# A change to a kernel

A Trainium2 kernel in raw Bass. Each change is traced through the code before it is run; then its result is given, and at the end why.

## The inputs

From the reference program:

~~~python
D_MODEL = 2048
BATCH = 1
SEQ = 256
DEPTH = 2
HEAD_DIM = 128
N_HEADS = D_MODEL // HEAD_DIM
H_DIFF = N_HEADS // 4
H_FOX = (N_HEADS - H_DIFF) // 2
H_DIL = N_HEADS - H_FOX - H_DIFF
DIFF_QK_DIM = HEAD_DIM // 2
DIFF_V_DIM = HEAD_DIM
DIL_PATTERNS = ((128, 1), (512, 4), (2048, 16))
Q_BLOCK = 128
NUM_BUCKETS = 32
MAX_DISTANCE = 2048
D_FF = 4 * D_MODEL
N_MOD = 6
RMS_EPS = 1e-6
FOX_QKV = 3 * H_FOX * HEAD_DIM
DIL_QKV = 3 * H_DIL * HEAD_DIM
DIFF_QK = 4 * H_DIFF * DIFF_QK_DIM
DIFF_V = H_DIFF * DIFF_V_DIM
P_IN = FOX_QKV + H_FOX + DIL_QKV + DIFF_QK + DIFF_V
SPLIT_IDX = [FOX_QKV, FOX_QKV + H_FOX, FOX_QKV + H_FOX + DIL_QKV, FOX_QKV + H_FOX + DIL_QKV + DIFF_QK]
kernel_name = "hybrid_fox_dilated_diff_adaln"
_drawn_inputs = setup_inputs
def setup_inputs(seed: int = 0) -> dict:
    key = jax.random.key(seed)
    ks = jax.random.split(key, 18)
    f32 = jnp.float32
    nrm = lambda k, shape, s: jax.random.normal(k, shape, f32) * s
    return {
        "x": nrm(ks[0], (BATCH, SEQ, D_MODEL), 1.0),
        "c": nrm(ks[1], (BATCH, D_MODEL), 1.0),
        "w_ada": nrm(ks[2], (DEPTH, D_MODEL, N_MOD * D_MODEL), 0.5 * D_MODEL ** -0.5),
        "b_ada": nrm(ks[3], (DEPTH, N_MOD * D_MODEL), 0.02),
        "norm1_g": 1.0 + nrm(ks[4], (DEPTH, D_MODEL), 0.05),
        "w_in": nrm(ks[5], (DEPTH, D_MODEL, P_IN), D_MODEL ** -0.5),
        "b_forget": 2.0 + nrm(ks[6], (DEPTH, H_FOX), 0.5),
        "lambda_q1": nrm(ks[7], (DEPTH, DIFF_QK_DIM), 0.1),
        "lambda_k1": nrm(ks[8], (DEPTH, DIFF_QK_DIM), 0.1),
        "lambda_q2": nrm(ks[9], (DEPTH, DIFF_QK_DIM), 0.1),
        "lambda_k2": nrm(ks[10], (DEPTH, DIFF_QK_DIM), 0.1),
        "diff_subln_g": 1.0 + nrm(ks[11], (DEPTH, DIFF_V_DIM), 0.05),
        "w_out": nrm(ks[12], (DEPTH, D_MODEL, D_MODEL), D_MODEL ** -0.5),
        "norm2_g": 1.0 + nrm(ks[13], (DEPTH, D_MODEL), 0.05),
        "w_mlp1": nrm(ks[14], (DEPTH, D_MODEL, D_FF), D_MODEL ** -0.5),
        "w_mlp2": nrm(ks[15], (DEPTH, D_FF, D_MODEL), D_FF ** -0.5),
        "rel_table": nrm(ks[16], (NUM_BUCKETS, H_DIL + H_DIFF), 0.5),
        "final_norm_g": 1.0 + nrm(ks[17], (D_MODEL,), 0.05),
    }
def setup_inputs(seed=0):
    import zlib
    import numpy as np
    out = dict(_drawn_inputs(seed))
    spreads = {}
    factors = {'lambda_q1': 3.587,
     'lambda_k1': 5.643,
     'lambda_q2': 8.0,
     'lambda_k2': 7.144,
     'diff_subln_g': 4.45}
    for name, (base, spread) in spreads.items():
        noise = np.random.default_rng([zlib.crc32(name.encode()), seed]).standard_normal(out[name].shape)
        drawn = base * np.exp(spread * noise) if base else spread * noise
        out[name] = __import__('jax').numpy.asarray(drawn.astype(out[name].dtype))
    for name, factor in factors.items():
        out[name] = (out[name] * factor).astype(out[name].dtype)
    return out
~~~

## The kernel

This version passes the check below. Parts that the changes do not touch are left out, as marked.

~~~python
from contextlib import ExitStack
import math
import numpy as np
import concourse.bass as bass
from concourse import mybir
F32 = mybir.dt.float32
F32R = mybir.dt.float32r
ALU = mybir.AluOpType
ACT = mybir.ActivationFunctionType
AX_X = mybir.AxisListType.X
P = 128
D = 2048
S = 256
DEPTH = 2
TB = S // P
KT = D // P
HD = 128
H_FOX, H_DIL, H_DIFF = 6, 6, 4
DQK = 64
# ... lines 20 to 23 left out
TOP = 3e38
NB = H_DIL + H_DIFF
NUM_BUCKETS, MAX_DISTANCE = 32, 2048
N = 512
CH = 8
RING = 4
GROUPS = 48
FF0 = 16
PART = 1024
PAIRS = 8
COL_FOX = 0
COL_F = 3 * H_FOX * HD
# ... lines 36 to 41 stand in the diff
TILES_11 = [1] * 6 + [0] * 2
TILES_OUT = [1] * 10 + [0] * 6 + [1] * 8 + [2] * 4 + [0] * 4
TILES_GATE2, TILES_NEXT = [1, 0, 1, 0] + [0] * 4, [1] * 4 + [0] * 4
START_TILES = 64
OWN_TILES = 128
PARTS = (START_TILES + OWN_TILES) // 16 * DEPTH
OUT_ORDER = ([(j, k) for j in (0, 1) for k in range(6)] + [(j, k) for j in (0, 1) for k in (6, 7)]
             + [(j, k) for j in (2, 3) for k in range(CH)])
# ... lines 50 to 75 left out
def trunk(nc, x, c, w_ada, b_ada, norm1_g, w_in, b_forget, lambda_q1, lambda_k1, lambda_q2, lambda_k2,
          diff_subln_g, w_out, norm2_g, w_mlp1, w_mlp2, rel_table, final_norm_g,
          hot, kinds, causal, tri, ident, flip, out):
    with ExitStack() as ctx:
# ... lines 80 to 84 left out
        x_res = sb("x_res", [P, TB, D])
        h_hi, h_lo = sb("h_hi", [P, KT, S], F32R), sb("h_lo", [P, KT, S], F32R)
# ... lines 87 to 104 left out
        ssq, ssum, msq, rstd = sb("ssq", [P, TB, 2]), sb("ssum", [P, TB]), sb("msq", [P, TB]), sb("rstd", [P, TB])
# ... lines 106 to 110 left out
        ps = ctx.enter_context(nc.psum_tensor("ps", [P, 8, 512], F32))
# ... lines 112 to 124 left out
        xn = area[:, 4096:6144].rearrange("p (b t n) -> p b t n", b=2, t=TB)
        h32 = area[:, 6144:7168].rearrange("p (b n) -> p b n", b=2)
# ... lines 127 to 144 left out
        mod_out = sem("mod_out")
# ... lines 146 to 150 left out
        stat_sum, stat_ms, stat_rstd = sem("stat_sum"), sem("stat_ms"), sem("stat_rstd")
        gsc_done = sem("gsc_done")
        xn_done = sem("xn_done")
        xt_done = sem("xt_done")
        h32_done, h_rounded, h_split = sem("h32_done"), sem("h_rounded"), sem("h_split")
# ... lines 156 to 171 left out
        bias_mm, dist_mm, dist_out, dist_saved, flipped_in, bias_out, lam_dot, lam_exp, lam_diff, lam_done = (sem(k) for k in (
# ... lines 173 to 179 left out
        def chunk_no(l, g):
            return CH * (GROUPS * l + g)
        W_IN_GROUPS, DVE_GROUPS, GATED_GROUPS = 12, 20, 12
# ... lines 183 to 186 left out
        def _(sp):
            def load_chunk(q, s, sources):
                sp.wait_ge(w_split, q + 1)
                for lo, width, src in sources:
                    sp.dma_start(w_raw[:, s, :, lo:lo + width], src).then_inc(w_landed[s], 32 // len(sources))
            def load_tile(layer, t, k, col):
# ... lines 193 to 205 stand in the diff
            sp.dma_start(rows_sb[48:80, :], norm2_g.rearrange("l (k p) -> (l k) p", p=P)).then_inc(s_rows, 16)
            sp.dma_start(ident_sb[:], ident).then_inc(s_rows, 16)
            for t in range(4):
                load_tile(0, t, t, 0)
# ... lines 210 to 215 left out
            for n, v in enumerate((lambda_q1, lambda_k1, lambda_q2, lambda_k2)):
                for l in range(DEPTH):
                    sp.dma_start(lam_sb[:, n, l, :], v[l:l + 1, :].to_broadcast([P, DQK])).then_inc(s_lam, 16)
            for l in range(DEPTH):
                sp.dma_start(sub_raw[:, l:l + 1], diff_subln_g[l].rearrange("(p a) -> p a", a=1)).then_inc(s_small, 16)
                for t in range(TB):
                    sp.dma_start(bf[:, l, t, :], b_forget[l:l + 1, :].to_broadcast([P, H_FOX])).then_inc(s_small, 16)
# ... lines 223 to 228 stand in the diff
                    sp.dma_start(scratch, by_dist).then_inc(dist_saved, 16)
                if t == 16:
                    sp.wait_ge(dist_saved, 16)
                    sp.dma_start(flipped, blocks).then_inc(flipped_in, 16)
            for l in range(DEPTH):
                wi = w_in[l].rearrange("(k p) n -> p k n", p=P)
# ... lines 235 to 265 stand in the diff
                    for n in range(sum(tiles_c[:s + 4]), sum(tiles_c[:s + 5])):
                        tile_c(n)
                for first in (0, 2):
                    counts = TILES_NEXT if first else TILES_GATE2
                    counts = [0] * 8 if first and l == DEPTH - 1 else counts
                    with sp.Fori(0, 2) as i:
                        def tile_e(n):
                            if first:
# ... lines 274 to 284 left out
            for n in range(4 * TB):
                t, j = n % TB, n // TB
                sp.wait_ge(y_final, n + 1)
                sp.dma_start(out[0, t * P:(t + 1) * P, N * j:N * j + N], x_res[:, t, N * j:N * j + N]).then_inc(s_out, 16)
            sp.wait_ge(s_out, 16 * 4 * TB)
        @block.gpsimd
        def _(pool):
            pool.sem_inc(w_split, RING)
            pool.sem_inc(w_used, RING)
# ... lines 294 to 300 left out
            def start_part(n, slot, free, layer, col):
# ... lines 302 to 305 left out
                pool.wait_ge(acc_zeroed, n + 1)
                pool.dma_start(ada_acc[0:1, slot, :], b_ada[layer:layer + 1, bass.ds(col, PART)]).then_inc(acc_bias[slot], 16)
            def inv_rms(n):
                pool.wait_ge(stat_ms, n + 1)
# ... lines 310 to 322 stand in the diff
                start_part(n0 + 5, 1, n0 + 4, l, 4 * D + PART)
                for a in range(2):
                    pool.wait_ge(yms_done, 2 * l + a + 1)
                    pool.tensor_tensor(yrs[:], yms[:], half_neg[:], ALU.pow).then_inc(yrs_done, 1)
                inv_rms(2 * l + 1)
                pool.wait_ge(h_split, 8 * (2 * l + 2))
                pool.memset(mlp_acc, 0.0).then_inc(acc_clear, 1)
                with pool.Fori(0, 2) as i:
                    start_part(n0 + 6 + i, 0, n0 + 6 + i, l, 5 * D + PART * i)
# ... lines 332 to 337 left out
        def _(act):
            def round_chunk(q, s, turn):
                act.wait_ge(w_landed[s], 32 * turn)
                act.wait_ge(w_used, q + 1)
                act.activation(w_hi[:, s], w_raw[:, s], ACT.Copy).then_inc(w_rounded, 1)
            def group(l, g, side, take_out, last=False):
                turn = 2 * GROUPS * l + 2 * g
                for n in range(4 if last else CH):
                    if n == 7:
                        take_out()
                    round_chunk(CH * GROUPS * l + CH * g + (n + 4), n % RING, turn + (2 + n // RING))
                    if n in side:
                        side[n]()
                if last:
                    take_out()
            def mod_column(n, dst):
                act.wait_ge(mod_summed, n + 1)
                act.activation(dst, ps[:, B_M, 0:8], ACT.Copy).then_inc(mod_out, 1)
            def mod_row(n, col):
                act.wait_ge(mod_summed, n + 1)
                act.activation(gate[:, bass.ds(col, N)], ps[:, B_Y, :], ACT.Copy)
                act.activation(gate[:, bass.ds(col + N, N)], ps[:, B_M, :], ACT.Copy).then_inc(mod_out, 1)
            def qkv_out(l, g, slot, bank):
                act.wait_ge(w_used, RING + CH * GROUPS * l + CH * g + CH)
                act.activation(qkv[:, slot, 0, :], ps[:, bank, :], ACT.Copy)
                act.activation(qkv[:, slot, 1, :], ps[:, bank + 1, :], ACT.Copy).then_inc(out_act, 1)
# ... lines 364 to 367 left out
            def exps(pair, maps):
                act.wait_ge(z_done, pair + 1)
                for m in range(maps):
                    for b in range(TB):
                        r = z[:, m, P * b:P + 2 * P * b]
                        last = act.activation(r, r, ACT.Exp, scale=-1.0, bias=low[:, 2 * m + b:2 * m + b + 1],
                                              accum_out=den[:, 2 * m + b:2 * m + b + 1])
                last.then_inc(exp_done, 1)
            def p_copy(pair):
                act.wait_ge(p_turned, pair + 1)
                act.activation(p_t[:, 0, :], ps[:, B_T, 0:384], ACT.Copy)
                act.activation(p_t[:, 1, :], ps[:, B_T + 1, 0:384], ACT.Copy).then_inc(p_copied, 1)
# ... lines 380 to 383 left out
            def y_squares(pair):
                act.wait_ge(y_done, pair + 1)
                for m in range(4):
                    last = act.activation(y32[:, m * P:(m + 1) * P], ps[:, B_Y, m * P:(m + 1) * P], ACT.Square,
                                          accum_out=yss[:, m:m + 1])
                last.then_inc(ysq_done, 1)
# ... lines 390 to 394 left out
            def squares_ahead(n, groups):
                act.wait_ge(out_dve, groups)
                for t in range(TB):
                    if t:
                        act.wait_ge(sq_done, 4 * n + 1)
                    act.activation(squares[0], x_res[:, t, 0:3 * N], ACT.Square, accum_out=ssq[:, t, 0:1]).then_inc(sq_done, 1)
            def squares_rest(n, firsts, groups):
                for t in range(TB):
# ... lines 403 to 407 left out
                    act.activation(squares[1], x_res[:, t, 3 * N:D], ACT.Square, accum_out=ssq[:, t, 1:2]).then_inc(sq_done, 1)
            def build_h(n):
                act.wait_ge(gsc_done, n + 1)
                for u in range(8):
                    act.wait_ge(xt_done, 8 * n + u + 1)
                    if u >= 2:
# ... lines 414 to 420 stand in the diff
                    act.activation(h_hi[:, 2 * u:2 * u + 2, :], h32[:, u % 2, :].rearrange("p (a n) -> p a n", a=2),
                                   ACT.Copy).then_inc(h_rounded, 1)
            act.wait_ge(rows_turned, 1)
            act.activation(cols[:], ps[:, B_T, 0:80], ACT.Copy).then_inc(cols_done, 1)
# ... lines 425 to 427 left out
            act.activation(by_dist, ps[0:NB, 0, 0:383], ACT.Copy).then_inc(dist_out, 1)
            for h in range(0, NB, 2):
                act.wait_ge(bias_mm, h // 2 + 1)
                act.activation(bias[:, h:h + 2, :], ps[:, h // 2 % 4, :].rearrange("p (a n) -> p a n", a=2), ACT.Copy)\
                   .then_inc(bias_out, 1)
            act.wait_ge(s_x, 32)
            act.wait_ge(fill_done, 1)
            for t in range(TB):
# ... lines 436 to 444 stand in the diff
                    squares_ahead(2 * l, DVE_GROUPS * l - 1)
                    squares_rest(2 * l, GATED_GROUPS * l, DVE_GROUPS * l)
                build_h(2 * l)
                def round_forget():
                    act.wait_ge(wf_landed, 16 * (l + 1))
                    act.activation(wf_hi[:], wf_raw[:], ACT.Copy).then_inc(wf_rounded, 1)
                def log_forget():
                    act.wait_ge(f_x, l + 1)
                    act.activation(fa[:], fx[:], ACT.Abs).then_inc(f_a, 1)
                    act.wait_ge(f_a, l + 1)
# ... lines 455 to 461 stand in the diff
                group(l, 1, {3: forget_copy, 5: lambda: mod_row(n0, 0)}, lambda: qkv_out(l, 1, 1, PAIR_T))
                with act.Fori(0, 3) as i:
                    def mixer(pair, k):
                        return {0: lambda: qk_copy(pair, HD ** -0.5), 1: lambda: exps(pair, 2),
                                3: lambda: p_copy(pair), 4: lambda: y_round(pair, k)}
                    group(l, 3 * i + 2, mixer(2 * i + pair0, 2 * i), lambda: qkv_out(l, 3 * i + 2, 2, PAIR_B))
                    group(l, 3 * i + 3, mixer(2 * i + (pair0 + 1), 2 * i + H_FOX), lambda: qkv_out(l, 3 * i + 3, 0, PAIR_A))
                    mods2 = mods[:, 1].rearrange("p a k -> p (a k)")
                    group(l, 3 * i + 4, {5: lambda: mod_column(i + (n0 + 1), mods2[:, bass.ds(8 * i, 8)])},
                          lambda: qkv_out(l, 3 * i + 4, 1, PAIR_T))
# ... lines 472 to 476 left out
                side = {0: lambda: qk_copy(pair, DQK ** -0.5), 2: lambda: exps(pair, 4), 5: lambda: p_copy(pair),
# ... lines 478 to 486 left out
                def quarter(first, i):
                    f = i + (4 * l + first)
                    for j in range(8):
                        def squared():
                            for b in range(2):
# ... lines 492 to 494 left out
                                act.activation(u32[:, b, :], ps[:, B_T + b, :], ACT.Square).then_inc(u32_done, 1)
# ... lines 496 to 499 left out
                        def relu():
                            act.wait_ge(w_used, 8 * CH * i + (RING + chunk_no(l, FF0) + 8 * CH * first + CH * (j + 1)))
                            bank = PAIR_A if j % 2 == 0 else PAIR_B
                            act.activation(u_tok[:, 0, :], ps[:, bank, :], ACT.Relu)
                            act.activation(u_tok[:, 1, :], ps[:, bank + 1, :], ACT.Relu).then_inc(relu_done, 1)
# ... lines 505 to 524 left out
        def _(dve):
            def split_chunk(q, s):
                dve.wait_ge(w_rounded, q + 1)
                dve.tensor_tensor(w_lo[:, s], w_raw[:, s], w_hi[:, s].bitcast(F32), ALU.subtract).then_inc(w_split, 1)
# ... lines 529 to 535 left out
            def group(l, g, counts, tile, side, take_out, last=False):
                for n in range(4 if last else CH):
                    if n == 7:
                        take_out()
                    split_chunk(CH * GROUPS * l + CH * g + (n + 4), n % RING)
                    for m in range(sum(counts[:n]), sum(counts[:n + 1])):
                        tile(m)
                    if n in side:
                        side[n]()
                if last:
                    take_out()
# ... lines 547 to 568 left out
            def diff_weights(l, pair, n):
# ... lines 570 to 572 left out
                dve.tensor_scalar(rlam[:], rden[:, 4:8], neglam[:, l:l + 1], None, ALU.mult).then_inc(rlam_done, 1)
                for m in range(2):
                    for b in range(TB):
                        r = z[:, m, P * b:P + 2 * P * b]
                        last = dve.tensor_scalar(r, r, rden[:, 2 * m + b:2 * m + b + 1], None, ALU.mult)
                last.then_inc(first_scaled, 1)
                dve.wait_ge(rlam_done, n + 1)
                dve.wait_ge(first_scaled, n + 1)
                for m in range(2):
                    for b in range(TB):
                        at = slice(P * b, P + 2 * P * b)
                        last = dve.scalar_tensor_tensor(out=z[:, m, at], in0=z[:, 2 + m, at],
                                                        scalar=rlam[:, 2 * m + b:2 * m + b + 1], in1=z[:, m, at],
                                                        op0=ALU.mult, op1=ALU.add)
                last.then_inc(p_done, 1)
            def y_split(pair, k):
                dve.wait_ge(y_hi, pair + 1)
                dve.tensor_tensor(u_lo[:, bass.ds(k, 2), :], ps[:, B_Y, :].rearrange("p (a n) -> p a n", a=2),
                                  u_hi[:, bass.ds(k, 2), :].bitcast(F32), ALU.subtract).then_inc(y_lo, 1)
            def y_norm(n):
                dve.wait_ge(ysq_done, n + 1)
                dve.tensor_scalar(yms[:], yss[:], 1.0 / HD, EPS, ALU.mult, ALU.add).then_inc(yms_done, 1)
                dve.wait_ge(yrs_done, n + 1)
                for m in range(4):
                    last = dve.tensor_scalar(y32[:, m * P:(m + 1) * P], ps[:, B_Y, m * P:(m + 1) * P], yrs[:, m:m + 1],
                                             None, ALU.mult)
                last.then_inc(yn_done, 1)
            def y_split_diff(pair, k):
                dve.wait_ge(y_hi, pair + 1)
                dve.tensor_tensor(u_lo[:, k:k + 2, :], y32.rearrange("p (a n) -> p a n", a=2),
                                  u_hi[:, k:k + 2, :].bitcast(F32), ALU.subtract).then_inc(y_lo, 1)
            def add_gated(d, gated_before, used, bank, col):
                dve.wait_ge(w_used, RING + used)
                if not (isinstance(d, int) and d == 0):
                    dve.wait_ge(out_dve, d)
                for t in range(TB):
                    dve.tensor_tensor(gated[:, t, :], ps[:, bank + t, :], gate[:, col:col + N], ALU.mult)\
                       .then_inc(gated_done, 1)
                for t in range(TB):
                    dve.wait_ge(gated_done, 2 * gated_before + t + 1)
                    dve.tensor_tensor(x_res[:, t, col:col + N], x_res[:, t, col:col + N], gated[:, t, :], ALU.add)\
                       .then_inc((x_first, out_dve)[t], 1)
            def norm_stats(n):
                dve.wait_ge(sq_done, 4 * n + 4)
# ... lines 617 to 649 stand in the diff
                    last = dve.tensor_tensor_reduce(lam_junk[:, 2 * a + l], lam_sb[:, 2 * a, l], lam_sb[:, 2 * a + 1, l],
                                                    1.0, 0.0, ALU.mult, ALU.add, lam_s[:, 2 * a + l:2 * a + l + 1])
            last.then_inc(lam_dot, 1)
            dve.wait_ge(lam_exp, 1)
            dve.tensor_tensor(lam_d[:], lam_e[:, 2:4], lam_e[:, 0:2], ALU.subtract).then_inc(lam_diff, 1)
            dve.wait_ge(lam_diff, 1)
            dve.wait_ge(s_small, 16 * 3 * DEPTH)
            for l in range(DEPTH):
                dve.tensor_scalar(neglam[:, l:l + 1], lam_d[:, l:l + 1], -lam_init(l), None, ALU.add)
                dve.tensor_scalar(sub_col[:, l:l + 1], sub_raw[:, l:l + 1], 1.0 - lam_init(l), None, ALU.mult)\
                   .then_inc(lam_done, 1)
            dve.wait_ge(cols_done, 1)
# ... lines 662 to 674 stand in the diff
                def forget_logits():
                    dve.wait_ge(f_logits, l + 1)
                    dve.tensor_tensor(fx[:], ps[:, B_M, 0:TB * H_FOX].rearrange("p (t h) -> p t h", t=TB), bf[:, l], ALU.add)\
                       .then_inc(f_x, 1)
                    dve.wait_ge(f_x, l + 1)
                    dve.tensor_scalar(fm[:], fx[:], 0.0, None, ALU.min).then_inc(f_min, 1)
                def forget_logs():
                    dve.wait_ge(f_min, l + 1)
                    dve.wait_ge(f_l, l + 1)
                    dve.tensor_tensor(lf[:], fm[:], fl[:], ALU.subtract).then_inc(f_log, 1)
                tile_a = lambda m: sum_tile(t0, m, 0, in0 + 1)
                group(l, 0, TILES_0, tile_a, {0: split_forget, 7: lambda: (forget_logits(), forget_logs())}, nothing)
                group(l, 1, TILES_1, lambda m: tile_a(8 + m), {}, nothing)
                with dve.Fori(0, 3) as i:
                    def tile_b(first):
                        return lambda m: sum_tile(16 * i + (t0 + 16), first + m, 1, i + (in1 + 1))
                    def own_rows():
                        dve.wait_ge(f_copied, l + 1)
                        for a in range(2):
                            last = dve.tensor_scalar(f_one[0:H_FOX, a, :], f_row[0:H_FOX, :],
                                                     ident_sb[0:H_FOX, bass.ds(2 * i + a, 1)], None, ALU.mult)
                        last.then_inc(f_masked, 1)
                    def take_bias():
                        dve.tensor_copy(pair_bias, bias[:, bass.ds(2 * i, 2), :]).then_inc(bias_taken, 1)
# ... lines 699 to 707 left out
                def tile_c(m):
# ... lines 709 to 777 left out
                for t in range(TB):
                    dve.wait_ge(acc_gated, TB * l + t + 1)
                    dve.tensor_tensor(x_res[:, t, :], x_res[:, t, :], mlp_acc[:, t, :], ALU.add).then_inc(acc_added, 1)
# ... lines 781 to 789 left out
            dve.wait_ge(stat_rstd, 2 * DEPTH + 1)
            for n in range(4 * TB):
                t, j = n % TB, n // TB
                dve.scalar_tensor_tensor(out=x_res[:, t, N * j:N * j + N], in0=x_res[:, t, N * j:N * j + N],
                                         scalar=rstd[:, t:t + 1], in1=final_g[:, N * j:N * j + N],
                                         op0=ALU.mult, op1=ALU.mult).then_inc(y_final, 1)
        @block.tensor
        def _(pe):
            def multiply(q, s, k, hi, lo, bank, first, last):
                pe.wait_ge(w_split, RING + q + 1)
                for a in range(2):
                    for t in range(TB):
# ... lines 802 to 805 left out
                        mm = pe.matmul(o, x_hi, w_lo[:, s, a, :], start=False, stop=last and a == 1)
                mm.then_inc(w_used, 1)
            def group(q, hi, lo, bank, side={}, ahead={}):
                for c in range(CH):
                    if c in ahead:
                        ahead[c]()
                    multiply(q + c, c % RING, c, hi, lo, bank, c == 0, c == CH - 1)
                    if c in side:
                        side[c]()
            def sum_columns(n, slot):
                pe.wait_ge(a_done, 16 * n + 20)
                if not (isinstance(n, int) and n == 0):
                    pe.wait_ge(mod_out, n)
                for m in range(8):
                    mm = pe.matmul(ps[:, B_M, m:m + 1], ada_acc[:, slot, m * P:(m + 1) * P], ones[:, 0:1], start=True, stop=True)
                mm.then_inc(mod_summed, 1)
            def sum_rows(n, slot):
                pe.wait_ge(a_done, 16 * n + 20)
# ... lines 824 to 848 stand in the diff
                    for a in range(2):
                        for t in range(TB):
                            mm = pe.transpose(ps[:, B_T + b, a * S + t * P:a * S + (t + 1) * P],
                                              qkv[:, slot, t, col + a * HD:col + (a + 1) * HD], ident_sb[:])
                mm.then_inc(qk_turned, 1)
            def score(pair, kind, parts, fox_pairs=None):
                pe.wait_ge(qk_copied, pair + 1)
                pe.wait_ge(y_lo, pair + 1)
                pe.wait_ge(mod_out, parts)
                if kind == "fox":
                    pe.wait_ge(f_masked, fox_pairs)
                for a in range(2):
                    for b in range(TB):
                        keys = P * (b + 1)
                        o = ps[:, B_Y + a, P * b:P * b + keys]
                        mm = pe.matmul(o, q_t[:, a * S + b * P:a * S + (b + 1) * P], k_t[:, a * S:a * S + keys],
                                       start=True, stop=kind != "fox")
                        if kind == "fox":
                            pe.matmul(o, f_one[0:H_FOX, a, b * P:(b + 1) * P], ones[0:H_FOX, 0:keys], start=False, stop=False)
                            mm = pe.matmul(o, minus[:, :], f_one[0:H_FOX, a, 0:keys], start=False, stop=True)
                mm.then_inc(scored, 1)
            def score_diff(pair, parts):
                pe.wait_ge(qk_copied, pair + 1)
                pe.wait_ge(y_lo, pair + 1)
                pe.wait_ge(mod_out, parts)
                for a in range(2):
                    for m in range(2):
                        r = slice(DQK * m, DQK * (m + 1))
                        for b in range(TB):
                            keys = P * (b + 1)
                            mm = pe.matmul(ps[:, B_T + 2 * a + m, P * b:P * b + keys],
                                           q_t[r, a * S + b * P:a * S + (b + 1) * P], k_t[r, a * S:a * S + keys],
                                           start=True, stop=True)
                mm.then_inc(scored, 1)
            def turn_p(pair):
                pe.wait_ge(p_done, pair + 1)
                for a in range(2):
                    for n in range(3):
                        mm = pe.transpose(ps[:, B_T + a, n * P:(n + 1) * P], z[:, a, n * P:(n + 1) * P], ident_sb[:])
                mm.then_inc(p_turned, 1)
            def mix(pair, slot, col):
                pe.wait_ge(p_copied, pair + 1)
                for a in range(2):
                    v = [qkv[:, slot, t, col + a * HD:col + (a + 1) * HD] for t in range(TB)]
                    pe.matmul(ps[:, B_Y, a * S:(a + 1) * S], v[0], p_t[:, a, 0:S], start=True, stop=False)
                    mm = pe.matmul(ps[:, B_Y, a * S + P:(a + 1) * S], v[1], p_t[:, a, S:384], start=False, stop=True)
                mm.then_inc(y_done, 1)
            def mix_diff(pair, slot, col):
                pe.wait_ge(p_copied, pair + 1)
                for a in range(2):
# ... lines 899 to 902 left out
                    mm = pe.matmul(o[1], p_t[:, a, 2 * P:3 * P], v[1], start=False, stop=True)
                mm.then_inc(y_done, 1)
            def turn_y(n):
                pe.wait_ge(yn_done, n + 1)
                for m in range(4):
                    mm = pe.transpose(ps[:, B_M, m * P:(m + 1) * P], y32[:, m * P:(m + 1) * P], ident_sb[:])
                mm.then_inc(yn_turned, 1)
            pe.wait_ge(s_rows, 64)
            pe.transpose(ps[:, B_T, 0:80], rows_sb, ident_sb[0:80, 0:80]).then_inc(rows_turned, 1)
            pe.wait_ge(s_const, 96)
            pe.matmul(ps[0:NB, 0, 0:383], table_sb, hot_sb, start=True, stop=True).then_inc(dist_mm, 1)
            pe.wait_ge(flipped_in, 16)
            for h in range(0, NB, 2):
                if h // 2 >= 4:
                    pe.wait_ge(bias_out, h // 2 - 3)
# ... lines 918 to 928 stand in the diff
                    for k in range(KT):
                        x_hi, x_lo = (v[:, k, t * P:(t + 1) * P] for v in (h_hi, h_lo))
                        o = ps[:, B_M, t * H_FOX:(t + 1) * H_FOX]
                        pe.matmul(o, x_hi, wf_hi[:, k, :], start=k == 0, stop=False)
                        pe.matmul(o, x_lo, wf_hi[:, k, :], start=False, stop=False)
                        mm = pe.matmul(o, x_hi, wf_lo[:, k, :], start=False, stop=k == KT - 1)
                mm.then_inc(f_logits, 1)
                def cumulate():
                    pe.wait_ge(f_log, l + 1)
                    o = ps[0:H_FOX, B_M, :]
                    pe.matmul(o[:, 0:P], lf[:, 0, :], tri_sb[:], start=True, stop=True)
                    pe.matmul(o[:, P:S], lf[:, 0, :], ones[:, 0:P], start=True, stop=False)
                    pe.matmul(o[:, P:S], lf[:, 1, :], tri_sb[:], start=False, stop=True).then_inc(f_sums, 1)
# ... lines 942 to 945 left out
                with pe.Fori(0, 3) as i:
                    q, pf, pd = 3 * CH * i + chunk_no(l, 2), 2 * i + pair0, 2 * i + (pair0 + 1)
                    parts = i + (n0 + 1)
# ... lines 949 to 966 left out
                side = {1: lambda: turn_qk(pair, outs + 12, (1, 0), (2, 0)), 3: lambda: score_diff(pair, n0 + 4),
                        6: lambda: turn_p(pair), 7: lambda: mix_diff(pair, 2, S), 9: lambda: turn_y(2 * l + 1),
                        13: lambda: (pe.wait_ge(y_lo, pair + 2), sum_rows(n0 + 4, 0)),
                        30: lambda: sum_columns(n0 + 5, 1)}
                for s, (j, k) in enumerate(OUT_ORDER):
                    bank = PAIR_A if j % 2 == 0 else PAIR_B
# ... lines 973 to 976 left out
                        else:
                            pe.wait_ge(out_dve, DVE_GROUPS * l + j - 1)
                    if j < 2 and k >= 6:
# ... lines 980 to 990 stand in the diff
                        before = 4 * i + (DVE_GROUPS * l + 4 + 4 * first)
                        for j in range(8):
                            def turn_hidden():
# ... lines 994 to 997 left out
                                for b in range(2):
                                    for a in range(2):
                                        for t in range(TB):
                                            col = (2 * b + a) * P
# ... lines 1002 to 1008 stand in the diff
                                pe.wait_ge(out_dve, before + j - 5)
                            if 1 <= j <= 4:
                                side[2] = turn_hidden
                            if j == 4:
                                ahead = {0: lambda: pe.wait_ge(u_split, 8 * f + 8), 6: lambda: pe.wait_ge(u_split, 8 * f + 9),
                                         7: lambda: pe.wait_ge(u_split, 8 * f + 10)}
                            if first and l < DEPTH - 1 and j in (4, 7):
                                side[1 + 5 * (j // 7)] = lambda: sum_columns(2 * i + (n0 + 8 + j // 7), j // 7)
                            if not first and j == 7:
# ... lines 1018 to 1034 left out
~~~

## The check

Each version is built for the chip and then run in the instruction-level simulator with its race detector on. The run must end, and the outputs must be finite and agree with the reference within bounds. A version can fail by a data race, a semaphore race, a deadlock, NaN or inf, wrong values, a read of memory that it has not written, or a refusal by the build. The simulator fills memory that was never written with NaN and refuses most reads of bytes that still belong to an earlier tile.

## Change 1, to the kernel above

~~~diff
--- before.py
+++ after.py
@@ -36,6 +36,7 @@
 COL_DIL = COL_F + H_FOX
 COL_DIFF = COL_DIL + 3 * H_DIL * HD
 PAIR_A, PAIR_B, PAIR_T = 0, 2, 4
+NORM_BANKS = (4, 5, 2, 3, 6, 7, 4, 5)
 B_T, B_Y, B_M = 4, 6, 7
 TILES_0, TILES_1 = [1] * 8, [2] * 4 + [0] * 4
 TILES_B = [[1] * 6 + [0] * 2, [1] * 6 + [0] * 2, [1] * 4 + [0] * 4]
@@ -193,13 +194,22 @@
                 sp.wait_ge(a_done, t + 1)
                 sp.dma_start(ada_raw[:, k % 4, :], w_ada[layer, k * P:(k + 1) * P, bass.ds(col, PART)])\
                   .then_inc(a_landed[k % 4], 16)
-            def group(q, sources, before, tiles):
-                for c in range(CH):
+            def group(q, sources, before, tiles, loaded=0):
+                for c in range(loaded, CH):
                     load_chunk(q + c, c % RING, sources(c))
                     counts, first, tile = before if c < 4 else tiles
                     at = c + 4 if c < 4 else c - 4
                     for n in range(first + sum(counts[:at]), first + sum(counts[:at + 1])):
                         tile(n)
+            def two(wi, first, second):
+                return lambda c: [(a * S, S, wi[:, 2 * c:2 * c + 2, bass.ds(col, S)])
+                                  for a, col in enumerate((first, second))]
+            def fox_qk(wi, i):
+                return two(wi, COL_FOX + S * i, COL_FOX + H_FOX * HD + S * i)
+            def fox_v_dil_q(wi, i):
+                return two(wi, COL_FOX + 2 * H_FOX * HD + S * i, COL_DIL + S * i)
+            def dil_kv(wi, i):
+                return two(wi, COL_DIL + H_DIL * HD + S * i, COL_DIL + 2 * H_DIL * HD + S * i)
             none = ([0] * 8, 0, None)
             sp.dma_start(rows_sb[0:16, :], c.rearrange("b (k p) -> (b k) p", p=P)).then_inc(s_rows, 16)
             sp.dma_start(rows_sb[16:48, :], norm1_g.rearrange("l (k p) -> (l k) p", p=P)).then_inc(s_rows, 16)
@@ -223,6 +233,9 @@
             for t in range(TB):
                 sp.dma_start(x_res[:, t, :], x[0, t * P:(t + 1) * P, :]).then_inc(s_x, 16)
             for t in range(4, START_TILES):
+                if t == 48:
+                    for s in range(RING):
+                        load_chunk(s, s, fox_qk(w_in[0].rearrange("(k p) n -> p k n", p=P), 0)(s))
                 load_tile(0, t, t % 16, t // 16 * PART)
                 if t == 8:
                     sp.wait_ge(dist_out, 1)
@@ -235,31 +248,22 @@
                 wo = w_out[l].rearrange("(k p) n -> p k n", p=P)
                 w1 = w_mlp1[l].rearrange("(k p) n -> p k n", p=P)
                 w2 = w_mlp2[l].rearrange("(k p) n -> p k n", p=P)
-                def two(first, second):
-                    return lambda c: [(a * S, S, wi[:, 2 * c:2 * c + 2, bass.ds(col, S)])
-                                      for a, col in enumerate((first, second))]
-                def fox_qk(i):
-                    return two(COL_FOX + S * i, COL_FOX + H_FOX * HD + S * i)
-                def fox_v_dil_q(i):
-                    return two(COL_FOX + 2 * H_FOX * HD + S * i, COL_DIL + S * i)
-                def dil_kv(i):
-                    return two(COL_DIL + H_DIL * HD + S * i, COL_DIL + 2 * H_DIL * HD + S * i)
                 t0 = tiles0(l)
                 tile_a = lambda n: load_tile(l, t0 + n, n, 2 * D)
-                group(chunk_no(l, 0), fox_qk(0), none, (TILES_0, 0, tile_a))
-                group(chunk_no(l, 1), fox_v_dil_q(0), (TILES_0, 0, tile_a), (TILES_1, 8, tile_a))
+                group(chunk_no(l, 0), fox_qk(wi, 0), none, (TILES_0, 0, tile_a), loaded=0 if l else RING)
+                group(chunk_no(l, 1), fox_v_dil_q(wi, 0), (TILES_0, 0, tile_a), (TILES_1, 8, tile_a))
                 def triple(i, qk, qv):
                     tile = lambda n: load_tile(l, t0 + 16 + 16 * i + n, n, 3 * D + PART * i)
                     q = chunk_no(l, 2) + 3 * CH * i
-                    group(q, dil_kv(i), none, (TILES_B[0], 0, tile))
+                    group(q, dil_kv(wi, i), none, (TILES_B[0], 0, tile))
                     group(q + CH, qk, (TILES_B[0], 0, tile), (TILES_B[1], 6, tile))
                     group(q + 2 * CH, qv, (TILES_B[1], 6, tile), (TILES_B[2], 12, tile))
                 with sp.Fori(0, 2) as i:
-                    triple(i, fox_qk(i + 1), fox_v_dil_q(i + 1))
-                triple(2, two(COL_DIFF, COL_DIFF + 512), two(COL_DIFF + S, COL_DIFF + 1024))
+                    triple(i, fox_qk(wi, i + 1), fox_v_dil_q(wi, i + 1))
+                triple(2, two(wi, COL_DIFF, COL_DIFF + 512), two(wi, COL_DIFF + S, COL_DIFF + 1024))
                 def tile_c(n):
                     load_tile(l, t0 + 64 + n, n % 16, (2 * D if n < 16 else 4 * D) + PART)
-                group(chunk_no(l, 11), two(COL_DIFF + 512 + S, COL_DIFF + 1024 + S), none, (TILES_11, 0, tile_c))
+                group(chunk_no(l, 11), two(wi, COL_DIFF + 512 + S, COL_DIFF + 1024 + S), none, (TILES_11, 0, tile_c))
                 tiles_c = TILES_11 + TILES_OUT
                 for s, (j, k) in enumerate(OUT_ORDER):
                     load_chunk(chunk_no(l, 12) + s, s % RING, [(0, N, wo[:, 2 * k:2 * k + 2, N * j:N * j + N])])
@@ -310,13 +314,16 @@
                 pool.tensor_tensor(rstd[:], msq[:], half_neg[:, 0:TB], ALU.pow).then_inc(stat_rstd, 1)
             for n in range(4):
                 start_part(n, n % 2, n - 1 if n >= 2 else None, 0, PART * n)
+                if n == 2:
+                    inv_rms(0)
             for l in range(DEPTH):
                 n0 = tiles0(l) // 16
                 if l:
                     pool.wait_ge(f_logits, l)
                 pool.dma_start(wf_raw[:], w_in[l][:, COL_F:COL_DIL].rearrange("(k p) n -> p k n", p=P)).then_inc(wf_landed, 16)
                 start_part(n0, 0, n0 - 1, l, 2 * D)
-                inv_rms(2 * l)
+                if l:
+                    inv_rms(2 * l)
                 with pool.Fori(0, 3) as i:
                     start_part(n0 + 1 + i, 1, n0 + 1 + i, l, 3 * D + PART * i)
                 start_part(n0 + 4, 0, n0 + 3, l, 2 * D + PART)
@@ -414,7 +421,7 @@
                         act.wait_ge(h_split, 8 * n + u - 1)
                     for a in range(2):
                         k = 2 * u + a
-                        last = act.activation(h32[:, u % 2, a * S:(a + 1) * S], ps[:, B_T + u % 2, a * S:(a + 1) * S],
+                        last = act.activation(h32[:, u % 2, a * S:(a + 1) * S], ps[:, NORM_BANKS[u], a * S:(a + 1) * S],
                                               ACT.Identity, scale=gsc[:, k:k + 1], bias=mods[:, n % 2, 0, k:k + 1])
                     last.then_inc(h32_done, 1)
                     act.wait_ge(h32_done, 8 * n + u + 1)
@@ -436,9 +443,10 @@
                 act.activation(area[:, D * (t + 1):D * (t + 2)], x_res[:, t, :], ACT.Square, accum_out=ssq[:, t, 0:1])\
                    .then_inc(sq_done, 2)
             for n in range(4):
+                if n == 3:
+                    for s in range(RING):
+                        round_chunk(s, s, 1)
                 mod_column(n, mods[:, 0, n // 2, 8 * (n % 2):8 * (n % 2) + 8])
-            for n in range(RING):
-                round_chunk(n, n, 1)
             for l in range(DEPTH):
                 n0, pair0, last_layer = tiles0(l) // 16, PAIRS * l, l == DEPTH - 1
                 if l:
@@ -455,7 +463,7 @@
                     act.activation(fe[:], fa[:], ACT.Exp, scale=-1.0).then_inc(f_e, 1)
                     act.wait_ge(f_e, l + 1)
                     act.activation(fl[:], fe[:], ACT.Ln, bias=1.0).then_inc(f_l, 1)
-                group(l, 0, {0: round_forget, 7: log_forget}, lambda: qkv_out(l, 0, 0, PAIR_B))
+                group(l, 0, {0: round_forget, 7: log_forget}, lambda: qkv_out(l, 0, 0, PAIR_A))
                 def forget_copy():
                     act.wait_ge(f_sums, l + 1)
                     act.activation(f_row[0:H_FOX, :], ps[0:H_FOX, B_M, 0:S], ACT.Copy).then_inc(f_copied, 1)
@@ -617,33 +625,32 @@
                 dve.tensor_tensor(ssum[:], ssq[:, :, 0], ssq[:, :, 1], ALU.add).then_inc(stat_sum, 1)
                 dve.wait_ge(stat_sum, n + 1)
                 dve.tensor_scalar(msq[:], ssum[:], 1.0 / D, EPS, ALU.mult, ALU.add).then_inc(stat_ms, 1)
-            def norm(n, parts):
-                norm_stats(n)
+            def scale_piece(n, s):
+                if s == 0:
+                    dve.wait_ge(stat_rstd, n + 1)
+                if s >= 2:
+                    dve.wait_ge(xt_done, 8 * n + 2 * s - 2)
+                for t in range(TB):
+                    last = dve.tensor_scalar(xn[:, s % 2, t, :], x_res[:, t, N * s:N * s + N], rstd[:, t:t + 1],
+                                             None, ALU.mult)
+                last.then_inc(xn_done, 1)
+            def gain_scale(n, parts):
                 dve.wait_ge(mod_out, parts)
                 gain = cols[:, 16 + 32 * (n % 2) + KT * (n // 2):32 + 32 * (n % 2) + KT * (n // 2)]
                 dve.scalar_tensor_tensor(out=gsc[:], in0=mods[:, n % 2, 1, :], scalar=1.0, in1=gain,
                                          op0=ALU.add, op1=ALU.mult).then_inc(gsc_done, 1)
-                dve.wait_ge(stat_rstd, n + 1)
-                def piece(s):
-                    if s >= 2:
-                        dve.wait_ge(xt_done, 8 * n + 2 * s - 2)
-                    for t in range(TB):
-                        last = dve.tensor_scalar(xn[:, s % 2, t, :], x_res[:, t, N * s:N * s + N], rstd[:, t:t + 1],
-                                                 None, ALU.mult)
-                    last.then_inc(xn_done, 1)
-                def lows(s):
-                    for u in (2 * s, 2 * s + 1):
-                        dve.wait_ge(h_rounded, 8 * n + u + 1)
-                        dve.tensor_tensor(h_lo[:, 2 * u:2 * u + 2, :], h32[:, u % 2, :].rearrange("p (a n) -> p a n", a=2),
-                                          h_hi[:, 2 * u:2 * u + 2, :].bitcast(F32), ALU.subtract).then_inc(h_split, 1)
-                piece(0)
-                piece(1)
-                lows(0)
-                piece(2)
-                lows(1)
-                piece(3)
-                lows(2)
-                lows(3)
+            def lows(n, s):
+                for u in (2 * s, 2 * s + 1):
+                    dve.wait_ge(h_rounded, 8 * n + u + 1)
+                    dve.tensor_tensor(h_lo[:, 2 * u:2 * u + 2, :], h32[:, u % 2, :].rearrange("p (a n) -> p a n", a=2),
+                                      h_hi[:, 2 * u:2 * u + 2, :].bitcast(F32), ALU.subtract).then_inc(h_split, 1)
+            def norm(n, parts):
+                gain_scale(n, parts)
+                norm_stats(n)
+                for s in range(4):
+                    scale_piece(n, s)
+                for s in range(4):
+                    lows(n, s)
             dve.wait_ge(s_lam, 16 * 4 * DEPTH)
             for a in range(2):
                 for l in range(DEPTH):
@@ -662,13 +669,25 @@
             for t in range(START_TILES):
                 n = t // 16
                 sum_tile(16 * n, t % 16, n % 2, n // 2 + 1)
-            for s in range(RING):
-                split_chunk(s, s)
+                if t == 24:
+                    norm_stats(0)
+                if t == 32:
+                    scale_piece(0, 0)
+                    scale_piece(0, 1)
+                if t in range(54, 54 + RING):
+                    split_chunk(t - 54, t - 54)
             for l in range(DEPTH):
                 t0, n0, pair0, last_layer = tiles0(l), tiles0(l) // 16, PAIRS * l, l == DEPTH - 1
                 in0, in1 = 2 + 6 * l, 2 + 6 * l
                 nothing = lambda: None
-                norm(2 * l, n0)
+                if l:
+                    norm(2 * l, n0)
+                else:
+                    gain_scale(0, n0)
+                    scale_piece(0, 2)
+                    scale_piece(0, 3)
+                    for s in range(4):
+                        lows(0, s)
                 def split_forget():
                     dve.wait_ge(wf_rounded, l + 1)
                     dve.tensor_tensor(wf_lo[:], wf_raw[:], wf_hi[:].bitcast(F32), ALU.subtract).then_inc(wf_split, 1)
@@ -824,25 +843,21 @@
                 pe.wait_ge(mod_out, n)
                 pe.matmul(ps[:, B_Y, :], ones[:, 0:P], ada_acc[:, slot, 0:N], start=True, stop=True)
                 pe.matmul(ps[:, B_M, :], ones[:, 0:P], ada_acc[:, slot, N:2 * N], start=True, stop=True).then_inc(mod_summed, 1)
-            def turn_piece(n, s):
+            def turn_piece(n, s, parts):
                 pe.wait_ge(xn_done, 4 * n + s + 1)
-                if s:
-                    pe.wait_ge(h32_done, 8 * n + 2 * s)
+                if s == 2:
+                    pe.wait_ge(mod_out, parts)
+                if s == 3:
+                    pe.wait_ge(h32_done, 8 * n + 2)
                 for u in range(2):
                     for a in range(2):
                         for t in range(TB):
                             col = (2 * u + a) * P
-                            mm = pe.transpose(ps[:, B_T + u, a * S + t * P:a * S + (t + 1) * P],
+                            mm = pe.transpose(ps[:, NORM_BANKS[2 * s + u], a * S + t * P:a * S + (t + 1) * P],
                                               xn[:, s % 2, t, col:col + P], ident_sb[:])
                     mm.then_inc(xt_done, 1)
-            def norm_group(n, q, bank, side={}):
-                def need(c):
-                    pe.wait_ge(h_split, 8 * n + c + 1)
-                turn_piece(n, 0)
-                turn_piece(n, 1)
-                group(q, h_hi, h_lo, bank, side, {
-                    0: lambda: need(0), 1: lambda: (turn_piece(n, 2), need(1)), 2: lambda: (turn_piece(n, 3), need(2)),
-                    3: lambda: need(3), 4: lambda: need(4), 5: lambda: need(5), 6: lambda: need(6), 7: lambda: need(7)})
+            def need_h(n):
+                return {c: (lambda c=c: pe.wait_ge(h_split, 8 * n + c + 1)) for c in range(CH)}
             def turn_qk(pair, outs, q, k):
                 pe.wait_ge(out_act, outs)
                 for b, (slot, col) in enumerate((q, k)):
@@ -918,11 +933,17 @@
                 pe.matmul(ps[:, h // 2 % 4, :], flip_sb, flipped[:, h:h + 2, :], start=True, stop=True).then_inc(bias_mm, 1)
             pe.wait_ge(fill_done, 1)
             for n in range(4):
+                if n == 3:
+                    turn_piece(0, 0, 0)
+                    pe.wait_ge(bias_out, NB // 2)
+                    turn_piece(0, 1, 0)
                 sum_columns(n, n % 2)
             for l in range(DEPTH):
                 n0, pair0 = tiles0(l) // 16, PAIRS * l
                 outs = W_IN_GROUPS * l
-                norm_group(2 * l, chunk_no(l, 0), PAIR_B)
+                for s in range(0 if l else 2, 4):
+                    turn_piece(2 * l, s, n0)
+                group(chunk_no(l, 0), h_hi, h_lo, PAIR_A, ahead=need_h(2 * l))
                 pe.wait_ge(wf_split, l + 1)
                 pe.wait_ge(mod_out, n0)
                 for t in range(TB):
@@ -980,11 +1001,8 @@
                         pe.wait_ge(y_lo, pair0 + k + 2)
                     multiply(chunk_no(l, 12) + s, s % RING, k, u_hi, u_lo, bank, k == 0, k == CH - 1)
                     side.get(s, lambda: None)()
-                turn_piece(2 * l + 1, 0)
-                turn_piece(2 * l + 1, 1)
-                turn_piece(2 * l + 1, 2)
-                turn_piece(2 * l + 1, 3)
-                pe.wait_ge(h_split, 8 * (2 * l + 2))
+                for s in range(4):
+                    turn_piece(2 * l + 1, s, n0 + 6)
                 for first in (0, 2):
                     with pe.Fori(0, 2) as i:
                         f = i + (4 * l + first)
@@ -1002,7 +1020,7 @@
                                             mm = pe.transpose(ps[:, B_T + b, a * S + t * P:a * S + (t + 1) * P],
                                                               u_tok[:, t, col:col + P], ident_sb[:])
                                     mm.then_inc(relu_turned, 1)
-                            ahead, side = {}, {}
+                            ahead, side = need_h(2 * l + 1) if j == 0 and not first else {}, {}
                             if j in (0, 1):
                                 pe.wait_ge(out_dve, before + j - 1)
                             if j in (6, 7):
~~~

### Trace

1. Hunks, in order.
   - `NORM_BANKS = (4, 5, 2, 3, 6, 7, 4, 5)`: a PSUM bank for each u of the normalised transposes.
   - SP: `two`, `fox_qk` and the others hoisted with `wi` passed in; `group` gets `loaded`.
   - SP: chunks 0 to 3 loaded at t == 48 into `w_raw`, on `w_landed`.
   - SP: the layer's groups call the hoisted helpers; group 0 of layer 0 skips four loads.
   - Pool: `inv_rms(0)` moves after `start_part(2)`.
   - ACT: `build_h` reads `NORM_BANKS[u]`.
   - ACT: the four rounds go before `mod_column(3)`; group 0 leaves from PAIR_A (banks 0, 1).
   - DVE: `norm` is cut into `scale_piece`, `gain_scale` and `lows`; layer 0's pieces 0 and 1 and the four chunk splits move into the 64-tile loop.
   - PE: `turn_piece` gets new banks and waits; `norm_group` becomes `need_h`; pieces 0 and 1 of norm 0 run before `sum_columns(3)`.
   - PE: group 0 runs on PAIR_A; the full `h_split` wait before the MLP becomes per-chunk waits.

2. SP loads. Does `load_chunk(s, s, ...)` at t == 48 block? It waits `w_split >= s + 1`, at most 4, and Pool gives `sem_inc(w_split, RING)`. Two DMAs of 16 each bring `w_landed[s]` to 32. Group 0 then runs c = 4..7; chunk 4 waits `w_split >= 5`, which is chunk 0's split. The skipped trips c = 0..3 carried `none`, whose counts are zero, so no tile is lost. For layer 1 `loaded=0`. Closed.

3. Startup, possible cycle. DVE at t = 24 calls `norm_stats(0)`, waiting `sq_done >= 4`; ACT's two squares give 2 each, after `bias_mm` 5. PE's bias products need `flipped_in`, issued by SP after `load_tile` 16, which waits `a_done >= 17`. Since `sum_columns(0)` waits 20 for part 0's sixteen tiles, `a_done` carries an offset of 4, so 17 means thirteen tiles. DVE reaches that before t = 24.

   At t = 32 DVE waits `stat_rstd >= 1`. Pool reaches `inv_rms(0)` after `start_part(2)`, whose free argument is part 1; `sum_columns(0)` needs only tiles 0..15. The body of `start_part` is partly left out, but DVE's `sum_tile` for t = 32 already needs part 2 started. Pool then goes on to `start_part(3)`, needed at t = 48. No cycle appears.

4. The rounds and splits. DVE at t = 54 waits `w_rounded >= 1`. ACT's `round_chunk(0,0,1)` follows `mod_column(2)`, which waits `mod_summed >= 3`; `sum_columns(2)` waits `a_done >= 52`, that is tile 47. Tile 54 is past that. `w_used >= q + 1` is met by Pool's 4. PE at n == 3 waits `xn_done` 1 and 2, given at t = 32, so `sum_columns(3)` is reached; its 68 is met after tile 63. Splits run once each for q = 0..3 at t = 54..57. Closed.

5. Early use of `xn`, `area[:, 4096:6144]`. ACT's square for t = 1 writes `area[:, 4096:6144]`, exactly these bytes. Does the early scaling race with it? `scale_piece(0, 0)` follows `stat_rstd`, from Pool after `stat_ms`, from DVE after `sq_done >= 4`. The same chain covers `s_x >= 32`, so `x_res` has landed, and `fill_done`. Any startup view in this range was already overwritten by that square. Slots: s = 2 waits `xt_done >= 2`, s = 3 waits 4, so PE has read slots 0 and 1. Closed.

6. Banks in norm 0. Piece 0 writes banks 4 and 5. Bank 4 last held `rows_turned`, read by ACT into `cols`; DVE waited `cols_done` before any scaling, and `xn_done` carries that order to PE. Piece 1 writes banks 2 and 3, used by the bias products h // 2 % 4; `pe.wait_ge(bias_out, NB // 2)` is 5, all of them. Piece 2 writes 6 and 7; the wait `mod_out >= 4` follows ACT's last read of B_M. Piece 3 writes 4 and 5 again after `h32_done >= 2`, the reads of u = 0 and 1. ACT is strict FIFO by the Trainium skill's PSUM page, and the increment sits on the second activation. No collision.

7. Deadlock inside a norm. All four pieces now precede `lows`. Piece 3 needs only `xt_done` 8n + 4, from PE turns 0 and 1, which need nothing of ACT's `build_h`. PE's turn 3 needs `h32_done` 8n + 2, and u = 0, 1 wait for no `h_split`. ACT at u = 2 needs `h_split` 8n + 1, given by DVE after piece 3. At u = 7 it needs 8n + 6, the split of u = 5. Progress holds. `gain_scale` before `norm_stats` only adds a wait on `mod_out`, whose increments do not depend on this norm: `gsc` itself needs them. The previous readers of `gsc` finished before the last `h_rounded` of the earlier norm.

8. Banks in norms 1 to 3. Banks 2 to 5 carry no printed PE wait besides `xn_done`. Is that enough? `xn_done` 4n + 1 follows DVE's earlier reads in its own order, and follows `sq_done` 4n + 4, which follows ACT's earlier reads. ACT's Square reads of B_T and DVE's PAIR_B reads in the out projection are thus covered. For 6 and 7 the wait `mod_out >= n0 + 6` covers `mod_column(n0 + 5)`, whose index is the sixth own part. For layer 1's first norm it is `n0`, all preceding parts. Closed.

9. Group 0 on PAIR_A. In layer 0 banks 0 and 1 held bias products; `bias_out` 5 precedes. In layer 1, the c = 0 wait of `need_h(2 * l)` is `h_split` 17, after DVE's whole previous layer and after ACT's previous Relu reads. ACT's `qkv_out(l, 0, 0, PAIR_A)` matches. Next writer of PAIR_A is group 3: does it wait for ACT's copy? Lines 949 to 966 are left out. The mixer's `qk_copy` at trip 0 of group 2 requires a `turn_qk` that must read the q and k made by group 0, under `pe.wait_ge(out_act, outs)`, and it writes bank 4, which group 1 used. `qkv_out` reads both banks before its increment, so a copy needed by that turn also frees PAIR_A. The printed lines give no contrary case, though the exact number is not visible. Group 2 on PAIR_B follows the c = 7 wait of `need_h(2 * l)`, which covers ACT's reads of banks 2 and 3; group 1 on PAIR_T and the forget logits on bank 7 likewise.

10. The removed MLP wait. `need_h(2 * l + 1)` is given at j == 0, first == 0. The conditional expression binds to the first element of the tuple, so `side` stays `{}`. Chunk c reads k = 2c and 2c + 1, the pair split by u = c, under `h_split >= 8n + c + 1`. The lambda binds `c=c`. In trip i = 1 the waits are already true. Turning hidden tiles into banks 4 and 5 begins at j = 1, after c = 7 has waited for all eight. Pool's `memset(mlp_acc)` keeps its own wait `8 * (2 * l + 2)`. The first four chunks were split before the norm, the later ones by DVE after `lows`; no cycle. The Relu waits `w_used` of a group that ended after all `h_split`, so reuse of `area` is ordered.

11. Values. Transposes keep columns and `ident_sb`; ACT uses the same k = 2u + a, `gsc` and `mods`, from the bank PE wrote for that u: `NORM_BANKS[2 * s + u]` against index 2s + u. The hoisted column expressions are unchanged. New operands are the old kinds: DVE in SBUF, ACT reading PSUM, PE writing within one bank.

12. Weighing. The riskiest new access is the piece 3 transpose into banks 4 and 5, closed by `pe.wait_ge(h32_done, 8 * n + 2)`, with the piece 1 write to banks 2 and 3 closed by `bias_out`. What remains is the unseen wait before group 3's PAIR_A. No fault is found in the printed lines; a pass is forecast.

Verdict before the run: it passes the check (chance of passing: 86 in 100).

### Result

The version passed the check.

## Why change 1 passed

A near version deadlocked:

~~~text
DeadlockException: Deadlock detected!
simulate(): machine quiescent with 10 timeline(s) still parked — deadlock:
  Core 0: PL waits for PE, PE waits for DVE, DVE waits for PL.
  The program has branches, so an instruction said to be still to come may never run.
  Core 0: PL is stuck at I-4558 (EventSemaphore, just before kernel.py:309): mod_summed (Sem115) is 2 and must be >= 3. PE I-11691 (Matmult, kernel.py:836) would add 1, but comes 8 instructions after I-11683, where PE is stuck; 13 more instructions would add to it.
[cut]
~~~

From that version to this one:

~~~diff
--- before.py
+++ after.py
@@ -315,4 +315,6 @@
             for n in range(4):
                 start_part(n, n % 2, n - 1 if n >= 2 else None, 0, PART * n)
+                if n == 2:
+                    inv_rms(0)
             for l in range(DEPTH):
                 n0 = tiles0(l) // 16
@@ -321,5 +323,6 @@
                 pool.dma_start(wf_raw[:], w_in[l][:, COL_F:COL_DIL].rearrange("(k p) n -> p k n", p=P)).then_inc(wf_landed, 16)
                 start_part(n0, 0, n0 - 1, l, 2 * D)
-                inv_rms(2 * l)
+                if l:
+                    inv_rms(2 * l)
                 with pool.Fori(0, 3) as i:
                     start_part(n0 + 1 + i, 1, n0 + 1 + i, l, 3 * D + PART * i)
~~~

The easiest place to break is the new wait inside the 64-tile start: at `if t == 32:` DVE calls `scale_piece(0, 0)`, which waits `stat_rstd` for 1. That increment comes from Pool's `inv_rms(0)`, so Pool must reach it without needing any tile that DVE sums after t = 32.

The line that keeps this right is `if n == 2:` with `inv_rms(0)`, just after `start_part(2, ...)`, whose free argument is 1. Read as a `mod_summed` count (likely, since the body is partly left out), it needs only `sum_columns(0)`, which waits `a_done` for 20, met by tiles 0 to 15.

The near version left `inv_rms(2 * l)` after `start_part(n0, 0, n0 - 1, l, 2 * D)`. With n0 = 4 the free argument is 3, which agrees with the message: `mod_summed` "is 2 and must be >= 3". The third increment is `sum_columns(2)`, which waits `a_done` for 52, that is tile 47. DVE stood at t = 32. The message gives the cycle, PL for PE, PE for DVE, DVE for PL; that DVE's wait is `stat_rstd` is read from the code.

The deciding rule comes from the code: an engine's later instruction cannot supply a wait that an earlier one of its own depends on. A chip run is not run.

The trace in hindsight. Step 3 decided it: it placed `inv_rms(0)` after `start_part(2)` and tested DVE's wait at t = 32 against it; the near run confirms that this order matters. Its "free argument is part 1" is false: the value is 1, likely a `mod_summed` count met by part 0's sum.

Step 8's "no printed PE wait besides `xn_done`" is false for piece 3 on banks 4 and 5, which also waits `h32_done` for 8n + 2, as step 6 says.

Step 9 rested on the left-out `out_act` counts for PAIR_A's next writer, step 3 on the unseen part of `start_part`, and step 10 partly on unseen DVE split order. The pass settles these doubts for this simulator run only.

To carry over. When a wait is moved early into a startup loop, follow its producer's earlier waits back to the loop, and check by count that each needs only trips already done: here `inv_rms(0)` had to precede a wait for a sum that needs tile 47.
